# hybrid delta-rule and state-space scan block with routed experts

A Trainium2 kernel in raw Bass, and a series of changes to it. Each change is traced through the code, then its result is given.

Five engine programs run side by side: SP issues most loads, PE the matmuls and transposes, ACT most PSUM copies and the activations, DVE the convolutions and gate arithmetic, and Pool masks, copies and indirect DMAs. After normalisation and the gate projection, a loop over `NM` column tiles projects `hT` into PSUM banks that alternate by `m % 2`. ACT copies each result to a padded buffer and increments `cin`, DVE convolves it, ACT applies silu and increments `silu`, and PE issues `aux` matmuls or transposes into `ps[6]` and `ps[7]`. Sixteen z blocks follow, and then a two-direction scan and a routed expert tail. Many buffers are parts of one `arena`, and counting semaphores alone order the engines.

## The inputs

The reference program's inputs, by name, type and shape:

~~~text
x: float32 [1, 1024, 1024]
c: float32 [1, 1024]
ctx: float32 [1, 256, 1024]
c_ctx: float32 [1024]
ada_w: float32 [1, 1024, 6144]
ada_b: float32 [1, 6144]
norm_g: float32 [1, 4, 1024]
w_in: float32 [1, 1024, 3616]
conv_w: float32 [1, 2560, 3, 3]
conv_b: float32 [1, 2560]
dn_A_log: float32 [1, 2, 4]
dn_dt_bias: float32 [1, 2, 4]
dn_norm_g: float32 [1, 128]
ssm_A_log: float32 [1, 2, 8]
ssm_dt_bias: float32 [1, 2, 8]
ssm_D: float32 [1, 8]
ssm_norm_g: float32 [1, 512]
w_out: float32 [1, 1024, 1024]
router_w: float32 [1, 1024, 16]
exp_w_gate: float32 [1, 16, 1024, 512]
exp_w_up: float32 [1, 16, 1024, 512]
exp_w_down: float32 [1, 16, 512, 1024]
~~~

## The kernel

This version passes the check below. Parts that the changes do not touch are left out, as marked.

~~~python
from contextlib import ExitStack
import concourse.bass as bass
from concourse import mybir
P = 128
F32 = mybir.dt.float32
U32 = mybir.dt.uint32
ALU = mybir.AluOpType
ACT = mybir.ActivationFunctionType
AX = mybir.AxisListType
EPS = 1e-6
NEG = -1.0e30
def hybrid_block(nc, x, c, ctx, c_ctx, ada_w, ada_b, norm_g, w_in, conv_w, conv_b, dn_A_log, dn_dt_bias,
                 dn_norm_g, ssm_A_log, ssm_dt_bias, ssm_D, ssm_norm_g, w_out, router_w,
                 exp_w_gate, exp_w_up, exp_w_down, out):
    T, D = x.shape[1:]
    TC = ctx.shape[1]
    DN_H, DK, SSM_H, SSM_P, SSM_G, GW = 4, 128, 8, 64, 2, 64
    KD = D // P
    NL, NC = T // P, TC // P
    NT = NL + NC
    TA = T + TC
    E_N, F = exp_w_gate.shape[1], exp_w_gate.shape[3]
    KF = F // P
    CAP = 2 * T // E_N
    GR = T // GW
    QK = DN_H * DK
    DI = SSM_H * SSM_P
    CONV_CH = conv_w.shape[1]
    HPG = SSM_H // SSM_G
    OFF_Q, OFF_K, OFF_V, OFF_X = 0, QK, 2 * QK, 3 * QK
    OFF_B, OFF_C = OFF_X + DI, OFF_X + DI + SSM_G * P
    OFF_Z = CONV_CH
    OFF_GATE = OFF_Z + QK + DI
    NGATE = w_in.shape[2] - OFF_GATE
    GD = DN_H + SSM_H
    assert CAP == P and NGATE == 2 * (2 * DN_H + SSM_H) and D == 8 * P and QK == 512 and DI == 512
    z_dram = nc.dram_tensor("z_dram", (NL, P, QK + DI), F32, kind="Internal").ap()
    scan_dram = nc.dram_tensor("scan_dram", (2, NL, P, QK + DI), F32, kind="Internal").ap()
    h2_dram = nc.dram_tensor("h2_dram", (T, D), F32, kind="Internal").ap()
    y_dram = nc.dram_tensor("y_dram", (T, D), F32, kind="Internal").ap()
    with ExitStack() as es:
        def sb(name, shape, dt=F32):
            return es.enter_context(nc.sbuf_tensor(name, shape, dt))
        sems = {}
        def sem(name):
            if name not in sems:
                sems[name] = es.enter_context(nc.semaphore(name))
            return sems[name]
# ... lines 49 to 53 left out
        NV = 2 * KD + 6 * KD + 4 * KD + CONV_CH // P + 1 + DI // P
        vcols = sb("vcols", [P, NV])
        V_C, V_CC, V_AB, V_NG = 0, KD, 2 * KD, 8 * KD
        V_CB, V_DG, V_SG = 12 * KD, 12 * KD + CONV_CH // P, 12 * KD + CONV_CH // P + 1
# ... lines 58 to 71 left out
        G = sb("G", [P, NT, 2, GD])
# ... lines 73 to 79 left out
        def take(n):
            at[0] += n
            assert at[0] <= 47700, at[0]
            return arena[:, at[0] - n:at[0]]
        kT = take(DN_H * TA).rearrange("p (h t) -> p h t", h=DN_H)
        qT = take(DN_H * T).rearrange("p (h t) -> p h t", h=DN_H)
        BT = take(SSM_G * TA).rearrange("p (h t) -> p h t", h=SSM_G)
        CT = take(SSM_G * T).rearrange("p (h t) -> p h t", h=SSM_G)
# ... lines 88 to 94 left out
        ABLK = 4096
# ... lines 96 to 98 left out
        NW = 4
# ... lines 100 to 104 left out
        GP = (GR + 2) * (GW + 2)
# ... lines 106 to 113 left out
        ps = [es.enter_context(nc.psum_tensor(f"ps{i}", [P, 512], F32)) for i in range(8)]
# ... lines 115 to 120 left out
        NAB = 2 * D // 512
        NLB = 4 * D // 512
        LATE = 4
# ... lines 124 to 136 left out
        NM = len(tiles)
        hflat = arena[:, W0:W0 + NT * D]
        beta_f = beta[:].rearrange("p t d h -> p t (d h)")
        eps_d, eps1, eps_q = sb("eps_d", [P, 1]), sb("eps1", [P, 1]), sb("eps_q", [P, 1])
        def n_aux(m):
            return late_before(m + 1) + sum((3 if tl[3] else 2) if tl[1] in "kq" else 3 if tl[1] in "vxB" else 0
                                            for tl in tiles[:m])
        def late_before(m):
            return min(max(m - LATE, 0), NLB)
# ... lines 146 to 156 left out
        Q_G, Q_EG, Q_EGT, Q_WT, Q_W = range(5)
        bank = [{"A": ps[4 * d], "B": ps[4 * d + 1], "C": ps[4 * d + 2], "D": ps[4 * d + 3]} for d in range(2)]
        DN, SM = slice(0, DN_H), slice(DN_H, GD)
        LV = 7
        def heads(ap, h=DN_H):
            return ap.rearrange("p (h n) -> p h n", h=h)
        def flat(ap):
            return ap.rearrange("p h n -> p (h n)")
        def bc(ap, n):
            return ap.unsqueeze(2).to_broadcast([P, ap.shape[1], n])
        def bh(ap, h=DN_H):
            return ap.unsqueeze(1).to_broadcast([P, h, ap.shape[1]])
        def tile_of(lat, t, d):
            n = NL if lat else NC
            return t + (0 if lat else NL) if d == 0 else t * -1 + (n - 1 + (0 if lat else NL))
        def number(lat, t):
            return t + NC if lat else t
        def now(step):
            d, lat, t = step
            return number(lat, t) * 2 + (d + 1)
        def past(step):
            d, lat, t = step
            return number(lat, t) * 2 + (d - 1)
        def now_lat(step):
            return step[2] * 2 + (step[0] + 1)
        def now_lv(step, per, lv):
            d, lat, t = step
            return number(lat, t) * (2 * per) + (d * per + lv)
        def started(step):
            return step[2] * 2 + (step[0] + 1)
        D_LAT = {"sqk": 0, "g8a": 1, "g8b": 2, "sc": 3, "yoff": 4, "ydiag": 5, "st": 6, "kv": 7}
        D_CTX = {"st": 0, "kv": 1}
        def d_before(step, use=None):
# ... lines 190 to 192 left out
            return t * len(D_CTX) + (D_CTX[use] if use else 0)
        def turns(eng, turn):
            turn(None, None, (0, False, 0))
            turn((0, False, 0), None, (1, False, 0))
            for t in range(1, NC):
                turn((1, False, t - 1), (0, False, t - 1), (0, False, t))
                turn((0, False, t), (1, False, t - 1), (1, False, t))
            turn((1, False, NC - 1), (0, False, NC - 1), (0, True, 0))
            turn((0, True, 0), (1, False, NC - 1), (1, True, 0))
            with eng.Fori(0, NL - 1) as t:
                turn((1, True, t), (0, True, t), (0, True, t + 1))
                turn((0, True, t + 1), (1, True, t), (1, True, t + 1))
            turn((1, True, NL - 1), (0, True, NL - 1), None)
            turn(None, (1, True, NL - 1), None)
        def pe_scan(pe):
            mm, tr = nc.tensor.matmul, nc.tensor.transpose
            def rows(out, g):
                for h in range(g.shape[1]):
                    last = tr(out[:, h * P:(h + 1) * P], g[:, h:h + 1].to_broadcast([P, P]), ident[:])
                return last
            def per_head(out, lhsT, rhs):
                for h in range(DN_H):
                    last = mm(out[:, h * P:(h + 1) * P], lhsT[:, h, :], rhs[:, h, :], start=True, stop=True)
                return last
# ... lines 217 to 221 left out
            def g8(step, half):
                d = step[0]
                D = bank_d(step, ("g8a", "g8b")[half])
                rows(D, gs[d][:, Q_G, DN_H + 4 * half:DN_H + 4 * half + 4]).then_inc(sem(f"scan_dps{d}"), 1)
# ... lines 226 to 237 left out
            def pre_b(step):
# ... lines 239 to 244 left out
                if lat:
                    D = bank_d(step, "sqk")
# ... lines 247 to 281 left out
            def scores(step):
                d = step[0]
                D = bank_d(step, "sc")
# ... lines 285 to 288 left out
            def from_state(step):
                d = step[0]
                D = bank_d(step, "yoff")
# ... lines 292 to 295 left out
            def from_chunk(step):
                d = step[0]
                D = bank_d(step, "ydiag")
# ... lines 299 to 303 left out
            def to_state(step):
                d = step[0]
                D = bank_d(step, "st")
# ... lines 307 to 335 left out
            def turn(own, post, pre):
                own_lat = own and own[1]
                for lv in range(1, LV):
                    if own:
                        level_a(own, lv)
                    if lv == 1 and post:
                        post_a(post)
                    if lv == 2 and post:
                        post_b(post)
                    if lv == 3 and post:
                        post_c(post)
                    if lv == 4 and pre:
                        pre_a(pre)
                    if lv == 5 and pre:
                        pre_b(pre)
                    if own:
                        level_b(own, lv)
                    if lv == 1 and own_lat:
                        g8(own, 1)
                    if lv == 2 and own_lat:
                        scores(own)
                    if lv == 3 and own_lat:
                        from_state(own)
                    if lv == 4 and own_lat:
                        from_chunk(own)
                    if lv == 5 and own:
                        to_state(own)
                    if own and lv < LV - 1:
                        level_c(own, lv)
                    if lv == 6 and pre:
                        pre_c(pre)
                        if pre[1]:
                            g8(pre, 0)
            turns(pe, turn)
        def act_scan(act):
# ... lines 371 to 375 left out
            def turn(own, post, pre):
                for lv in range(1, LV):
                    if own and lv < LV - 1:
                        d = own[0]
                        act.wait_ge(sem("scan_yps"), now_lv(own, LV - 2, lv))
                        a(flat(Y[d]), bank[d]["C"][:], ACT.Copy).then_inc(sem("scan_y"), 1)
                    if lv == 1 and own and own[1]:
                        act.wait_ge(sem(f"scan_dread{d}"), d_before(own, "g8b") + 1)
                        a(flat(E8[d]), flat(E8[d]), ACT.Exp).then_inc(sem("scan_e8"), 1)
                    if lv == 1 and post:
                        d = post[0]
                        act.wait_ge(sem("scan_vn"), now(post))
                        a(flat(X[d]), bank[d]["B"][:], ACT.Copy).then_inc(sem("scan_vnc"), 1)
                    if lv == 2 and post and post[1]:
                        d = post[0]
                        act.wait_ge(sem("scan_o"), now_lat(post))
                        act.wait_ge(sem(f"ost_out{d}"), post[2] * 16 + 16)
                        a(ost[d][:, 0:QK], bank[d]["A"][:], ACT.Copy).then_inc(sem("scan_oc"), 1)
                    if lv == 4 and pre:
                        d, lat, t = pre
                        act.wait_ge(sem("scan_diff"), now(pre))
                        a(flat(E[d]), flat(E[d]), ACT.Exp).then_inc(sem("scan_eexp"), 1)
                        if lat or t > 0:
                            act.wait_ge(sem("scan_ks"), past(pre))
                        a(flat(kgT[d]), bank[d]["A"][:], ACT.Exp).then_inc(sem("scan_egrow"), 1)
                    if lv == 6 and pre:
                        d = pre[0]
                        act.wait_ge(sem("scan_xps"), now(pre))
                        a(flat(X[d]), bank[d]["A"][:], ACT.Copy).then_inc(sem("scan_x"), 1)
            turns(act, turn)
        def dve_scan(dve, link):
# ... lines 407 to 413 left out
            def d_full(step, use):
                dve.wait_ge(sem(f"scan_dps{step[0]}"), d_before(step, use) + 1)
                return bank[step[0]]["D"]
# ... lines 417 to 422 left out
            def g8(step, half):
                d = step[0]
                D = d_full(step, ("g8a", "g8b")[half])
                diff(d, E8[d][:, 4 * half:4 * half + 4, :], D, DN_H + 4 * half).then_inc(sem(f"scan_dread{d}"), 1)
# ... lines 427 to 440 left out
            def pre_c(step):
                d = step[0]
                dve.wait_ge(sem("scan_y0a"), now(step))
                v.tensor_tensor(Y[d], Y[d], bh(ident[:]), ALU.add).then_inc(sem("scan_y0"), 1)
                if step[1]:
                    D = d_full(step, "sqk")
# ... lines 447 to 468 left out
            def scores(step):
                d = step[0]
                D = d_full(step, "sc")
# ... lines 472 to 476 left out
            def from_state(step):
                d, lat, t = step
                D = d_full(step, "yoff")
# ... lines 480 to 482 left out
            def from_chunk(step):
                d = step[0]
                D = d_full(step, "ydiag")
# ... lines 486 to 488 left out
            def to_state(step):
                d = step[0]
                D = d_full(step, "st")
# ... lines 492 to 499 left out
            def post_c(step):
                d = step[0]
                D = d_full(step, "kv")
                dve.wait_ge(sem("scan_sg"), now(step))
                v.tensor_tensor(S[d], S[d], heads(D[:]), ALU.add).then_inc(sem(f"scan_dread{d}"), 1)
            def turn(own, post, pre):
                own_lat = own and own[1]
                for lv in range(1, LV):
                    if own:
                        level_a(own, lv)
                    if lv == 2 and own_lat:
                        g8(own, 1)
                    if lv == 3 and own_lat:
                        scores(own)
                    if lv == 4 and own_lat:
                        from_state(own)
                    if lv == 5 and own_lat:
                        from_chunk(own)
                    if lv == 6 and own:
                        to_state(own)
                    if lv == 6 and pre:
                        pre_c(pre)
                    if own:
                        level_b(own, lv)
                    if lv == 1 and post:
                        post_a(post)
                    if lv == 3 and post:
                        post_c(post)
                    if lv == 4 and pre:
                        pre_a(pre)
                    if lv == 5 and pre:
                        pre_b(pre)
                    if lv == 6 and pre:
                        pre_d(pre)
            turns(dve, turn)
        def pool_scan(pool):
            p = nc.gpsimd
            def turn(own, post, pre):
                if post:
                    d = post[0]
                    pool.wait_ge(sem("scan_ks"), now(post))
                    if post[1]:
                        pool.wait_ge(sem("scan_o"), now_lat(post))
                    p.tensor_tensor(S[d], S[d], bc(gs[d][:, Q_EGT, DN], P), ALU.mult).then_inc(sem("scan_sg"), 1)
                if pre:
                    d, lat, t = pre
                    ti = tile_of(lat, t, d)
                    if post:
                        pool.wait_ge(sem(f"scan_dread{d}"), d_before(post, "kv"))
                        pool.wait_ge(sem("scan_sg"), now(post))
                    p.tensor_copy(gs[d].rearrange("p q g -> p (q g)"),
                                  pack[:, bass.ds(ti, 1), d, :, :].rearrange("p a q g -> p (a q g)"))\
                        .then_inc(sem("scan_gs"), 1)
                    p.tensor_copy(kTs[d], kT[:, :, bass.ds(ti * P, P)]).then_inc(sem("scan_kst"), 1)
                    if lat:
                        p.tensor_copy(BTs[d], BT[:, :, bass.ds(ti * P, P)])
                        p.tensor_copy(CTs[d], CT[:, :, bass.ds(ti * P, P)])
                    p.tensor_copy(flat(Bts[d]), Btok[:, bass.ds(ti, 1), :].rearrange("p a n -> p (a n)"))\
                        .then_inc(sem("scan_cst"), 1)
                if own:
                    d, lat, t = own
                    if lat:
                        pool.wait_ge(sem(f"scan_dps{d}"), d_before(own, "yoff") + 1)
                    elif t == 0 and d == 0:
                        pool.wait_ge(sem("state0"), 4)
                    p.tensor_tensor(hs[d], hs[d], bc(gs[d][:, Q_EGT, SM], SSM_P), ALU.mult).then_inc(sem("scan_hg"), 1)
                if pre:
                    d, lat, t = pre
                    pool.wait_ge(sem("scan_gs"), now(pre))
                    pool.wait_ge(sem("scan_eexp"), now(pre))
                    p.tensor_tensor(E[d], E[d], bc(gs[d][:, Q_W, DN], P), ALU.mult).then_inc(sem("scan_ebeta"), 1)
                    xt = xtok[:, bass.ds(tile_of(lat, t, d), 1), :].rearrange("p a (h n) -> p (a h) n", h=SSM_H)
                    p.tensor_tensor(xdt[d], xt, bc(gs[d][:, Q_W, SM], SSM_P), ALU.mult)
                    p.tensor_tensor(xw[d], xt, bc(gs[d][:, Q_WT, SM], SSM_P), ALU.mult).then_inc(sem("scan_xst"), 1)
                    pool.wait_ge(sem("scan_egrow"), now(pre))
                    if lat:
                        p.tensor_tensor(qgT[d], qT[:, :, bass.ds(tile_of(lat, t, d) * P, P)], kgT[d], ALU.mult)\
                            .then_inc(sem("scan_qg"), 1)
                    pool.wait_ge(sem("scan_kst"), now(pre))
                    p.tensor_tensor(kgT[d], kTs[d], kgT[d], ALU.mult).then_inc(sem("scan_kg"), 1)
            pool.wait_ge(sem("pack"), 2)
            pool.wait_ge(sem("zps"), 2 * NL)
            for i in range(2):
                pool.wait_ge(sem(f"z_out{i}"), 16 * NL)
            p.memset(zero, 0.0).then_inc(sem("zero"), 1)
            turns(pool, turn)
        def sp_scan(sp_):
            for d in range(2):
                sp_.sem_inc(sem(f"ost_out{d}"), 16)
            y_zero_t = y_dram.rearrange("(t p) d -> t p d", p=P)
            sp_.wait_ge(sem("zero"), 1)
            for t in range(NL):
                for h in range(2):
                    sp_.dma_start(y_zero_t[t, :, h * 512:(h + 1) * 512], zero).then_inc(sem("y_zero"), 16)
            with sp_.Fori(0, NL - 1) as t:
                for d in range(2):
                    scan_store(sp_, d, t)
# ... lines 597 to 633 left out
        NX = 4
# ... lines 635 to 642 left out
        wg_e = exp_w_gate.rearrange("a e (k p) n -> (a e) p k n", p=P)
        wu_e = exp_w_up.rearrange("a e (k p) n -> (a e) p k n", p=P)
        wd_e = exp_w_down.rearrange("a e (k p) n -> (a e) p k n", p=P)
        h2_t = h2_dram.rearrange("(t p) d -> t p d", p=P)
        y_t = y_dram.rearrange("(t p) d -> t p d", p=P)
        out_t = out.rearrange("a (t p) d -> (a t) p d", p=P)
        N_SCAN = NC * len(D_CTX) + NL * len(D_LAT)
        ORD = [NL // 2 - 1 - t // 2 if t % 2 == 0 else NL // 2 + t // 2 for t in range(NL)]
        def scan_over(eng):
            eng.wait_ge(sem("y_zero"), 32 * NL)
            for d in range(2):
                eng.wait_ge(sem(f"scan_dread{d}"), N_SCAN)
                eng.wait_ge(sem("scan_oc"), 2 * (NL + 1))
                eng.wait_ge(sem(f"ost_out{d}"), 16 * (NL + 1))
        def sp_tail(sp_):
            sp_.wait_ge(sem("scan_kst"), 2 * NT)
            sp_.wait_ge(sem("scan_qg"), 2 * NL)
            for d in range(2):
                sp_.wait_ge(sem(f"scan_dps{d}"), d_before((d, True, NL - 1), "sqk") + 1)
# ... lines 662 to 690 left out
            for e in range(E_N):
                if e == 1:
                    sp_.wait_ge(sem("logit"), NL)
                    sp_.wait_ge(sem("y_zero"), 32 * NL)
                if e >= 2:
                    sp_.wait_ge(sem("down"), e - 1)
# ... lines 697 to 705 left out
        def pe_tail(pe):
# ... lines 707 to 764 left out
            tr(ps[0][:, 0:E_N], topf, ident[0:E_N, 0:E_N])
            tr(ps[0][:, E_N:2 * E_N], topv, ident[0:E_N, 0:E_N]).then_inc(sem("topT"), 1)
            pe.wait_ge(sem("idx"), 2)
            def xs_transposed(e):
# ... lines 769 to 800 left out
        def act_tail(act):
            a = nc.scalar.activation
            scan_over(act)
            def sqrt_of(src, dst, n, name, c):
                a(dst, src, ACT.Sqrt, scale=1.0 / n, bias=eps1[:]).then_inc(sem(name), c)
# ... lines 806 to 867 left out
            for h in range(2):
                a(affT[:, h * 512:(h + 1) * 512], ps[2 + h][0:E_N, :], ACT.Copy).then_inc(sem("affT"), 1)
            for e in range(E_N + 1):
                if e < E_N:
# ... lines 872 to 878 left out
                if e >= 1:
                    s = (e - 1) % 2
                    act.wait_ge(sem("hidps"), e)
                    a(hidT[s], heads(ps[4][:]), ACT.Copy).then_inc(sem("hidT"), 1)
                if e < E_N:
                    s = e % 2
                    act.wait_ge(sem("gu"), e + 1)
                    a(hid[s], ps[2][:], ACT.Silu).then_inc(sem("sg"), 1)
            for t in range(NL):
                act.wait_ge(sem(f"tile_in{t // 2}"), 64)
# ... lines 889 to 994 left out
        def pool_tail(pool):
            p = nc.gpsimd
            scan_over(pool)
            for t in range(NL):
                pool.wait_ge(sem("h2"), t + 1)
                pool.dma_start(h2_t[ORD[t]], h2[t % 2]).then_inc(sem(f"h2_out{t % 2}"), 16)
            pool.wait_ge(sem("idx"), 2)
            for i in range(2):
                pool.wait_ge(sem(f"h2_out{i}"), 16 * NL // 2)
            pool.wait_ge(sem("y_zero"), 32 * NL)
            def gather(e):
                p.indirect_dma_start(xs[e % NX], None, h2_dram,
                                     bass.IndirectOffsetOnAxis(ap=idxT[:, e:e + 1], axis=0))\
                    .then_inc(sem(f"xs_in{e % NX}"), 16)
            for e in range(NX):
                gather(e)
            for e in range(E_N):
                if 1 <= e <= E_N - NX:
                    pool.wait_ge(sem("xsps"), e)
                    gather(e + NX - 1)
                pool.wait_ge(sem("ye"), e + 1)
                if e >= 1:
                    pool.wait_ge(sem("y_sc"), 16 * e)
                p.indirect_dma_start(y_dram, bass.IndirectOffsetOnAxis(ap=idxT[:, e:e + 1], axis=0), ye[e % 2], None,
                                     compute_op=ALU.add).then_inc(sem("y_sc"), 16)
# ... lines 1020 to 1033 left out
        def late_load(b):
            nc.sync.dma_start(lring[b % 2], ada_k[:, :, (NAB + b) * 512:(NAB + b + 1) * 512])\
                .then_inc(sem(f"late_in{b % 2}"), 16)
        @block.sync
        def _(sp_):
# ... lines 1039 to 1047 left out
            for t in range(NT):
                src = x_t[t] if t < NL else ctx_t[t - NL]
                sp_.dma_start(xall[:, t, :], src).then_inc(sem(f"tile_in{t // 2}"), 16)
            sp_.dma_start(wring[0][:, :, 0:NGATE], w_k[:, :, OFF_GATE:OFF_GATE + NGATE]).then_inc(sem("w_in0"), 16)
            for m in range(NM):
                s = (m + 1) % NW
                if m + 1 >= NW:
                    sp_.wait_ge(sem("w_used"), m + 1 - NW + 1)
                col = tiles[m][0]
                sp_.dma_start(wring[s], w_k[:, :, col:col + P]).then_inc(sem(f"w_in{s}"), 16)
                if NW - 1 <= m < NW + 1:
                    late_load(m - NW + 1)
                elif 2 <= m - NW - 1 < NLB:
                    b = m - NW - 1
                    sp_.wait_ge(sem("aux_used"), n_aux(b - 2 + LATE - 1) + 1)
                    late_load(b)
            for i in range(NM + 1, NM + 1 + NW):
                s = i % NW
                sp_.wait_ge(sem("w_used"), i - NW + 1)
                sp_.dma_start(wring[s], w_k[:, :, OFF_Z + s * P:OFF_Z + (s + 1) * P]).then_inc(sem(f"w_in{s}"), 16)
            sp_.wait_ge(sem("conv"), NM)
            sp_.wait_ge(sem("silu"), NM)
            sp_.dma_start(wz1, w_k[:, :, OFF_Z + 512:OFF_Z + 1024]).then_inc(sem("wz_in"), 16)
            sp_scan(sp_)
            sp_tail(sp_)
        def arrived(eng, m):
            s = (m + 1) % NW
            eng.wait_ge(sem(f"w_in{s}"), 16 * ((m + 1) // NW + 1))
        @block.gpsimd
        def _(pool):
            nc.gpsimd.memset(ident[:], 0.0).then_inc(sem("c1"), 1)
            nc.gpsimd.memset(ones[:], 1.0).then_inc(sem("c1"), 1)
            nc.gpsimd.memset(neg_mask[:], 0.0).then_inc(sem("c1"), 1)
# ... lines 1081 to 1112 left out
            assert n == N_C1[0]
            for m in range(NM):
                kind, i, has_ctx = tiles[m][1:]
                if kind in "kq":
                    n_kq = i + 1 if kind == "k" else DN_H + i + 1
                    dst = {"k": kT, "q": qT}[kind][:, i, :]
                    pool.wait_ge(sem("nrm_rec"), n_kq)
                    nc.gpsimd.tensor_tensor(dst, dst, ctmp[:, 0:TA if has_ctx else T], ALU.mult)\
                        .then_inc(sem("nrm_mul"), 1)
            pool_scan(pool)
            pool_tail(pool)
        NXG = (NL + 3) // 4 + 1
        XG = [(0, 4), (4, 4), (8, 2)]
        assert NL == 8 and NC == 2
        def parts_of(m):
            return [(0, 512), (512, 512)] + ([(1024, TC)] if tiles[m][3] else [])
        def n_kq(m):
            return sum(tl[1] in "kq" for tl in tiles[:m])
        @block.tensor
        def _(pe):
            pe.wait_ge(sem("c1"), N_C1[0])
            pe.wait_ge(sem("small_in"), 16 * len(small))
            nc.tensor.transpose(ps[0][:, 0:NV], vrows, ident[0:NV, 0:NV]).then_inc(sem("vT"), 1)
            nc.tensor.matmul(ps[1][:, 0:56], ones[0:1, :], srow[0:1, :], start=True, stop=True)\
                .then_inc(sem("vT"), 1)
            pe.wait_ge(sem("silu_c"), 2)
# ... lines 1139 to 1148 left out
            for j in range(2 * KD):
                last = nc.tensor.transpose(ps[1][:, 2 * j:2 * j + 2], mrow[:, j * P:(j + 1) * P], ident[0:2, 0:2])
            last.then_inc(sem("vT"), 1)
            n = 0
            for t0, nt in XG:
                pe.wait_ge(sem("xn"), t0 + nt)
                for k in range(KD):
                    if n >= 4:
                        pe.wait_ge(sem("hT"), n - 3)
                    for i in range(nt):
                        last = nc.tensor.transpose(ps[4 + n % 4][:, i * P:(i + 1) * P],
                                                   xall[:, t0 + i, k * P:(k + 1) * P], ident[:])
                    last.then_inc(sem("xT"), 1)
                    n += 1
            pe.wait_ge(sem("hT"), n)
            pe.wait_ge(sem("w_in0"), 16)
            for t in range(NT):
                for k in range(KD):
                    last = nc.tensor.matmul(ps[3][:, t * NGATE:(t + 1) * NGATE], hT[:, k, t * P:(t + 1) * P],
                                            wring[0][:, k, 0:NGATE], start=(k == 0), stop=(k == KD - 1))
            last.then_inc(sem("w_used"), 1)
            aux = 0
            for m in range(NM + 1):
                if m < NM:
                    arrived(pe, m)
                    if m >= 2:
                        pe.wait_ge(sem("cin"), m - 1)
                    if m == 1:
                        pe.wait_ge(sem("graw"), 1)
                    for gi, (o, w) in enumerate(parts_of(m)):
                        for k in range(KD):
                            last = nc.tensor.matmul(ps[3 * (m % 2) + gi][:, 0:w], wring[(m + 1) % NW][:, k, :],
                                                    hT[:, k, o:o + w], start=(k == 0), stop=(k == KD - 1))
                    last.then_inc(sem("w_used"), 1)
                if m == 0:
                    pe.wait_ge(sem("logg"), 1)
                    for d in range(2):
                        nc.tensor.matmul(ps[7][:, d * NT * GD:(d + 1) * NT * GD], cum_mask[:, d, :],
                                         ga[:, :, d, :], start=True, stop=True)
                    nc.tensor.matmul(ps[7][:, 240:480], ones[:], ga[:].rearrange("p t d g -> p (t d g)"),
                                     start=True, stop=True).then_inc(sem("Gps"), 1)
                if late_before(m + 1) > late_before(m):
                    b = m - LATE
                    pe.wait_ge(sem("late"), b + 1)
                    pe.wait_ge(sem("aux_used"), aux - 1)
                    for q in range(4):
                        last = nc.tensor.matmul(ps[6 + aux % 2][:, q:q + 1], lring[b % 2][:, 0, q * P:(q + 1) * P],
                                                ones[:, 0:1], start=True, stop=True)
                    last.then_inc(sem("aux"), 1)
                    aux += 1
                if m >= 1:
                    kind, i, has_ctx = tiles[m - 1][1:]
                    pe.wait_ge(sem("silu"), m)
                    if m == 1:
                        pe.wait_ge(sem("Gev"), 2)
                    if kind in "kq":
                        for o, w in parts_of(m - 1):
                            if aux >= 2:
                                pe.wait_ge(sem("aux_used"), aux - 1)
                            nc.tensor.matmul(ps[6 + aux % 2][:, 0:w], ones[:], ctmp[:, o:o + w],
                                             start=True, stop=True).then_inc(sem("aux"), 1)
                            aux += 1
                    elif kind in "vxB":
                        src = BT[:, i, :] if kind == "B" else ctmp
                        for t0, nt in XG:
                            if aux >= 2:
                                pe.wait_ge(sem("aux_used"), aux - 1)
                            for q in range(nt):
                                last = nc.tensor.transpose(ps[6 + aux % 2][:, q * P:(q + 1) * P],
                                                           src[:, (t0 + q) * P:(t0 + q + 1) * P], ident[:])
                            last.then_inc(sem("aux"), 1)
                            aux += 1
            pe.wait_ge(sem("cin"), NM)
            for zb in range(2 * NL):
                if zb == 0:
                    for i in range(NW):
                        arrived(pe, NM + i)
                if zb == NL:
                    pe.wait_ge(sem("wz_in"), 16)
                if zb >= 4:
                    pe.wait_ge(sem("zsb"), zb - 3)
                t = zb % NL
                for k in range(KD):
                    w = wz0[:, :, k, :] if zb < NL else wz1[:, k, :].rearrange("p (s n) -> p s n", s=NW)
                    last = nc.tensor.matmul(ps[zb % 4][:].rearrange("p (s n) -> p s n", s=NW),
                                            hT[:, k, t * P:(t + 1) * P], w, start=(k == 0), stop=(k == KD - 1))
                last.then_inc(sem("zps"), 1)
            pe_scan(pe)
            pe_tail(pe)
        @block.scalar
        def _(act):
            act.dma_start(taps[:], taps_k).then_inc(sem("taps_in"), 16)
            act.dma_start(rw[:], rw_k).then_inc(sem("taps_in"), 16)
            act.wait_ge(sem("vcols"), 2)
            for j, v0 in enumerate((V_C, V_CC)):
                nc.scalar.activation(silu_c[:, :, j], vcols[:, v0:v0 + KD], ACT.Silu).then_inc(sem("silu_c"), 1)
            for t in range(NT):
                act.wait_ge(sem(f"tile_in{t // 2}"), 32)
                nc.scalar.activation(hflat[:, t * D:(t + 1) * D], xall[:, t, :], ACT.Square,
# ... lines 1248 to 1252 left out
            n = 0
            for t0, nt in XG:
                j = 0 if t0 < NL else 1
                for k in range(KD):
                    act.wait_ge(sem("xT"), n + 1)
                    nc.scalar.activation(hT[:, k, t0 * P:(t0 + nt) * P], ps[4 + n % 4][:, 0:nt * P], ACT.Identity,
                                         bias=mods[:, k, j:j + 1], scale=gain1[:, k, j:j + 1])\
                        .then_inc(sem("hT"), 1)
                    n += 1
            act.wait_ge(sem("gabs"), 2)
            nc.scalar.activation(beta_f, beta_f, ACT.Exp).then_inc(sem("gexp"), 1)
            nc.scalar.activation(gb[:], gb[:], ACT.Exp).then_inc(sem("gexp"), 1)
            nc.scalar.activation(gneg[:], sbc[:, 24:48].rearrange("p (d g) -> p d g", d=2), ACT.Exp)\
                .then_inc(sem("gexp"), 1)
            act.wait_ge(sem("gln"), 1)
            nc.scalar.activation(eG[:], G[:], ACT.Ln).then_inc(sem("gln_out"), 1)
            act.wait_ge(sem("Gev"), 3)
            nc.scalar.activation(eG[:], G[:], ACT.Exp).then_inc(sem("eG"), 1)
            nc.scalar.activation(eGt[:], gb[:], ACT.Exp).then_inc(sem("eG"), 1)
            nc.scalar.activation(wtail[:], ga[:], ACT.Exp).then_inc(sem("eG"), 1)
            aux = 0
            for m in range(NM + 1):
                if late_before(m + 1) > late_before(m):
                    act.wait_ge(sem("aux"), aux + 1)
                    j = 2 * KD + 4 * (m - LATE)
                    nc.scalar.activation(mods[:, j:j + 4, 0], ps[6 + aux % 2][:, 0:4], ACT.Copy)\
                        .then_inc(sem("aux_used"), 1)
                    aux += 1
                if m >= 1:
# ... lines 1282 to 1290 left out
                    if kind in "kq":
                        ins.then_inc(sem("silu_kq"), 1)
                        act.wait_ge(sem("silu_kq"), n_kq(mm) + 1)
                        ins = nc.scalar.activation(ctmp[:, 0:w], dst, ACT.Square)
                    ins.then_inc(sem("silu"), 1)
                    if kind in "kq":
                        f = 1.0 if kind == "k" else float(DK)
                        eb = eps1 if kind == "k" else eps_q
                        for o, ww in parts_of(mm):
                            act.wait_ge(sem("aux"), aux + 1)
                            nc.scalar.activation(ctmp[:, o:o + ww], ps[6 + aux % 2][:, 0:ww], ACT.Sqrt, scale=f,
                                                 bias=eb[:]).then_inc(sem("aux_used"), 1)
                            aux += 1
                    elif kind in "vxB":
                        for t0, nt in XG:
                            act.wait_ge(sem("aux"), aux + 1)
                            dstt = {"v": vtok, "x": xtok, "B": Btok}[kind]
                            nc.scalar.activation(dstt[:, t0:t0 + nt, i * P:(i + 1) * P],
                                                 ps[6 + aux % 2][:, 0:nt * P].rearrange("p (t c) -> p t c", c=P),
                                                 ACT.Copy).then_inc(sem("aux_used"), 1)
                            aux += 1
                if m < NM:
                    act.wait_ge(sem("w_used"), m + 2)
                    if m == 0:
                        act.wait_ge(sem("pad"), 4)
                    if m >= 2:
                        act.wait_ge(sem("conv"), m - 1)
                    for gi in range(2):
                        last = nc.scalar.activation(
                            cin_l[m % 2][:, 1 + 8 * gi:9 + 8 * gi, 1:1 + GW],
                            ps[3 * (m % 2) + gi][:].rearrange("p (r c) -> p r c", c=GW), ACT.Copy)
                    if tiles[m][3]:
                        last = nc.scalar.activation(cin_c[m % 2][:, 1:1 + TC], ps[3 * (m % 2) + 2][:, 0:TC],
                                                    ACT.Copy)
                    last.then_inc(sem("cin"), 1)
            for zb in range(2 * NL):
                act.wait_ge(sem("zps"), zb + 1)
                if zb >= 2:
                    act.wait_ge(sem(f"z_out{zb % 2}"), 16 * (zb // 2))
                nc.scalar.activation(zst[zb % 2], ps[zb % 4][:], ACT.Silu).then_inc(sem("zsb"), 1)
                act.wait_ge(sem("zsb"), zb + 1)
                act.dma_start(z_dram[zb % NL, :, (zb // NL) * 512:(zb // NL + 1) * 512], zst[zb % 2])\
                    .then_inc(sem(f"z_out{zb % 2}"), 16)
            act_scan(act)
            act_tail(act)
        @block.vector
        def _(dve):
            chain = [0]
            def link(ins):
                chain[0] += 1
                ins.then_inc(sem("dve_chain"), 1)
                dve.wait_ge(sem("dve_chain"), chain[0])
# ... lines 1343 to 1358 left out
                                 vcols[:, V_AB:V_AB + 2 * KD].unsqueeze(2).to_broadcast([P, 2 * KD, 2]), ALU.add))
            v.scalar_tensor_tensor(gain1[:], mods[:, KD:2 * KD, :], 1.0,
                                   vcols[:, V_NG:V_NG + KD].unsqueeze(2).to_broadcast([P, KD, 2]),
                                   ALU.add, ALU.mult).then_inc(sem("gain1"), 1)
            for t in range(NT):
                dve.wait_ge(sem("rms"), t + 1)
                link(v.reciprocal(rstd[:, t:t + 1], rstd[:, t:t + 1]))
                v.tensor_scalar(xall[:, t, :], xall[:, t, :], rstd[:, t:t + 1], None, ALU.mult)\
                    .then_inc(sem("xn"), 1)
            dve.wait_ge(sem("w_used"), 1)
            v.tensor_copy(gates[:], ps[3][:, 0:NT * NGATE].rearrange("p (t g) -> p t g", g=NGATE))\
                .then_inc(sem("graw"), 1)
            dve.wait_ge(sem("graw"), 1)
            v.scalar_tensor_tensor(beta_f, gates[:, :, 0:2 * DN_H], -1.0, gates[:, :, 0:2 * DN_H],
                                   ALU.mult, ALU.min).then_inc(sem("gabs"), 1)
            for d in range(2):
                a0, t0 = 2 * DN_H + d * DN_H, 4 * DN_H + d * SSM_H
                for g0, n, c0 in ((0, DN_H, a0), (DN_H, SSM_H, t0)):
                    ins = v.tensor_tensor(ga[:, :, d, g0:g0 + n], gates[:, :, c0:c0 + n],
                                          sbc[:, d * GD + g0:d * GD + g0 + n].unsqueeze(1).to_broadcast([P, NT, n]),
                                          ALU.add)
            link(ins)
            gaf, gbf, Gf, eGf, eGtf, spf = (a[:].rearrange("p t d g -> p (t d g)") for a in (ga, gb, G, eG, eGt, sp))
            v.scalar_tensor_tensor(gbf, gaf, -1.0, gaf, ALU.mult, ALU.min).then_inc(sem("gabs"), 1)
            dve.wait_ge(sem("gexp"), 3)
            link(v.scalar_tensor_tensor(gates[:, :, 0:2 * DN_H], gates[:, :, 0:2 * DN_H], 0.0, beta_f,
                                        ALU.is_ge, ALU.max))
            link(v.tensor_scalar(beta_f, beta_f, 1.0, None, ALU.add))
            link(v.reciprocal(beta_f, beta_f))
            link(v.tensor_tensor(beta_f, beta_f, gates[:, :, 0:2 * DN_H], ALU.mult))
            v.tensor_scalar(Gf, gbf, 1.0, None, ALU.add).then_inc(sem("gln"), 1)
            dve.wait_ge(sem("gln_out"), 1)
            link(v.tensor_scalar(Gf, Gf, -1.0, None, ALU.add))
            link(v.tensor_scalar(eGtf, Gf, 0.0, None, ALU.is_equal))
            v.tensor_tensor(Gf, Gf, eGtf, ALU.add)
            link(v.tensor_tensor(eGf, eGf, eGtf, ALU.add))
            link(v.reciprocal(Gf, Gf))
            link(v.tensor_tensor(Gf, Gf, eGf, ALU.mult))
            link(v.tensor_tensor(Gf, Gf, gbf, ALU.mult))
            link(v.scalar_tensor_tensor(spf, gaf, 0.0, Gf, ALU.max, ALU.add))
            v.scalar_tensor_tensor(ga[:].rearrange("p t d g -> p t (d g)"), sp[:].rearrange("p t d g -> p t (d g)"),
                                   -1.0, gneg[:].rearrange("p d g -> p (d g)").unsqueeze(1)
                                   .to_broadcast([P, NT, 2 * GD]), ALU.mult, ALU.mult).then_inc(sem("logg"), 1)
            dve.wait_ge(sem("Gps"), 1)
            v.tensor_copy(G[:], ps[7][:, 0:240].rearrange("p (d t g) -> p t d g", d=2, g=GD)).then_inc(sem("Gev"), 1)
            v.tensor_copy(gbf, ps[7][:, 240:480]).then_inc(sem("Gev"), 1)
            dve.wait_ge(sem("Gev"), 2)
            v.tensor_tensor(gaf, gbf, Gf, ALU.subtract).then_inc(sem("Gev"), 1)
            dve.wait_ge(sem("eG"), 3)
            v.tensor_tensor(wtail[:, :, :, 0:DN_H], wtail[:, :, :, 0:DN_H], beta[:], ALU.mult).then_inc(sem("wtail"), 1)
            v.tensor_tensor(wtail[:, :, :, DN_H:GD], wtail[:, :, :, DN_H:GD], sp[:, :, :, DN_H:GD], ALU.mult)\
                .then_inc(sem("wtail"), 1)
            dve.wait_ge(sem("taps_in"), 32)
            for m in range(NM + 1):
                if m >= 1 and tiles[m - 1][1] in "kq":
                    w = TA if tiles[m - 1][3] else T
                    dve.wait_ge(sem("aux_used"), n_aux(m))
                    v.reciprocal(ctmp[:, 0:w], ctmp[:, 0:w]).then_inc(sem("nrm_rec"), 1)
                if m == NM:
                    break
                col, kind, i, has_ctx = tiles[m]
                tp = taps[:, col // P, :]
                acc = cacc[m % 2]
                accg = acc[:, 0:T].rearrange("p (r c) -> p r c", c=GW)
                dve.wait_ge(sem("cin"), m + 1)
                if m >= 2:
                    dve.wait_ge(sem("silu"), m - 1)
                if has_ctx:
                    link(v.tensor_scalar(acc[:, T:TA], cin_c[m % 2][:, 0:TC], tp[:, 3:4], None, ALU.mult))
# ... lines 1428 to 1448 left out
            dve.wait_ge(sem("nrm_mul"), 2 * DN_H)
            dve.wait_ge(sem("aux_used"), n_aux(NM))
            dve.wait_ge(sem("wtail"), 2)
            for d in range(2):
# ... lines 1453 to 1458 left out
def kernel(**inputs):
# ... lines 1460 to 1467 left out
    args = [nc.dram_tensor(n, arrays[n].shape, mybir.dt.from_np(arrays[n].dtype), kind="ExternalInput").ap()
            for n in names]
    out = nc.dram_tensor("out", arrays["x"].shape, F32, kind="ExternalOutput").ap()
# ... lines 1471 to 1474 left out
~~~

## The check

Each version is built for the chip and then run in the instruction-level simulator with its race detector on. The run must end, and the outputs must be finite and agree with the reference within bounds. A version can fail by a data race (a PSUM bank conflict among them), a semaphore race, a deadlock, NaN or inf, wrong values, a read of memory that it has not written, or a refusal by the build. The simulator fills memory that was never written with NaN and refuses most reads of bytes that still belong to an earlier tile.

## Change 1, to the kernel above

This one passes the check and is taken as given; a later change starts from it.

~~~diff
--- before.py
+++ after.py
@@ -1121,7 +1121,7 @@
                         .then_inc(sem("nrm_mul"), 1)
             pool_scan(pool)
             pool_tail(pool)
-        NXG = (NL + 3) // 4 + 1
+        zbank = (ps[0], ps[1], ps[2], ps[6])
         XG = [(0, 4), (4, 4), (8, 2)]
         assert NL == 8 and NC == 2
         def parts_of(m):
@@ -1162,11 +1162,16 @@
                     n += 1
             pe.wait_ge(sem("hT"), n)
             pe.wait_ge(sem("w_in0"), 16)
+            for gi, (o, w) in enumerate(parts_of(0)):
+                for k in range(KD):
+                    last = nc.tensor.matmul(ps[3 + gi][0:NGATE, 0:w], wring[0][:, k, 0:NGATE], hT[:, k, o:o + w],
+                                            start=(k == 0), stop=(k == KD - 1))
+            last.then_inc(sem("w_used"), 1)
+            pe.wait_ge(sem("graw"), 1)
             for t in range(NT):
-                for k in range(KD):
-                    last = nc.tensor.matmul(ps[3][:, t * NGATE:(t + 1) * NGATE], hT[:, k, t * P:(t + 1) * P],
-                                            wring[0][:, k, 0:NGATE], start=(k == 0), stop=(k == KD - 1))
-            last.then_inc(sem("w_used"), 1)
+                last = nc.tensor.transpose(ps[7][:, t * NGATE:(t + 1) * NGATE], ctmp[0:NGATE, t * P:(t + 1) * P],
+                                           ident[0:NGATE, 0:NGATE])
+            last.then_inc(sem("Gps"), 1)
             aux = 0
             for m in range(NM + 1):
                 if m < NM:
@@ -1198,7 +1203,8 @@
                     aux += 1
                 if m >= 1:
                     kind, i, has_ctx = tiles[m - 1][1:]
-                    pe.wait_ge(sem("silu"), m)
+                    if kind != "C":
+                        pe.wait_ge(sem("silu"), m)
                     if m == 1:
                         pe.wait_ge(sem("Gev"), 2)
                     if kind in "kq":
@@ -1218,7 +1224,8 @@
                                                            src[:, (t0 + q) * P:(t0 + q + 1) * P], ident[:])
                             last.then_inc(sem("aux"), 1)
                             aux += 1
-            pe.wait_ge(sem("cin"), NM)
+            pe.wait_ge(sem("cin"), NM - 1)
+            pe.wait_ge(sem("aux_used"), n_aux(NM))
             for zb in range(2 * NL):
                 if zb == 0:
                     for i in range(NW):
@@ -1230,7 +1237,7 @@
                 t = zb % NL
                 for k in range(KD):
                     w = wz0[:, :, k, :] if zb < NL else wz1[:, k, :].rearrange("p (s n) -> p s n", s=NW)
-                    last = nc.tensor.matmul(ps[zb % 4][:].rearrange("p (s n) -> p s n", s=NW),
+                    last = nc.tensor.matmul(zbank[zb % 4][:].rearrange("p (s n) -> p s n", s=NW),
                                             hT[:, k, t * P:(t + 1) * P], w, start=(k == 0), stop=(k == KD - 1))
                 last.then_inc(sem("zps"), 1)
             pe_scan(pe)
@@ -1259,6 +1266,10 @@
                                          bias=mods[:, k, j:j + 1], scale=gain1[:, k, j:j + 1])\
                         .then_inc(sem("hT"), 1)
                     n += 1
+            act.wait_ge(sem("w_used"), 1)
+            for gi, (o, w) in enumerate(parts_of(0)):
+                last = nc.scalar.activation(ctmp[0:NGATE, o:o + w], ps[3 + gi][0:NGATE, 0:w], ACT.Copy)
+            last.then_inc(sem("graw"), 1)
             act.wait_ge(sem("gabs"), 2)
             nc.scalar.activation(beta_f, beta_f, ACT.Exp).then_inc(sem("gexp"), 1)
             nc.scalar.activation(gb[:], gb[:], ACT.Exp).then_inc(sem("gexp"), 1)
@@ -1323,11 +1334,12 @@
                         last = nc.scalar.activation(cin_c[m % 2][:, 1:1 + TC], ps[3 * (m % 2) + 2][:, 0:TC],
                                                     ACT.Copy)
                     last.then_inc(sem("cin"), 1)
+            act.wait_ge(sem("silu"), NM)
             for zb in range(2 * NL):
                 act.wait_ge(sem("zps"), zb + 1)
                 if zb >= 2:
                     act.wait_ge(sem(f"z_out{zb % 2}"), 16 * (zb // 2))
-                nc.scalar.activation(zst[zb % 2], ps[zb % 4][:], ACT.Silu).then_inc(sem("zsb"), 1)
+                nc.scalar.activation(zst[zb % 2], zbank[zb % 4][:], ACT.Silu).then_inc(sem("zsb"), 1)
                 act.wait_ge(sem("zsb"), zb + 1)
                 act.dma_start(z_dram[zb % NL, :, (zb // NL) * 512:(zb // NL + 1) * 512], zst[zb % 2])\
                     .then_inc(sem(f"z_out{zb % 2}"), 16)
@@ -1365,10 +1377,10 @@
                 link(v.reciprocal(rstd[:, t:t + 1], rstd[:, t:t + 1]))
                 v.tensor_scalar(xall[:, t, :], xall[:, t, :], rstd[:, t:t + 1], None, ALU.mult)\
                     .then_inc(sem("xn"), 1)
-            dve.wait_ge(sem("w_used"), 1)
-            v.tensor_copy(gates[:], ps[3][:, 0:NT * NGATE].rearrange("p (t g) -> p t g", g=NGATE))\
+            dve.wait_ge(sem("Gps"), 1)
+            v.tensor_copy(gates[:], ps[7][:, 0:NT * NGATE].rearrange("p (t g) -> p t g", g=NGATE))\
                 .then_inc(sem("graw"), 1)
-            dve.wait_ge(sem("graw"), 1)
+            dve.wait_ge(sem("graw"), 2)
             v.scalar_tensor_tensor(beta_f, gates[:, :, 0:2 * DN_H], -1.0, gates[:, :, 0:2 * DN_H],
                                    ALU.mult, ALU.min).then_inc(sem("gabs"), 1)
             for d in range(2):
@@ -1399,7 +1411,7 @@
             v.scalar_tensor_tensor(ga[:].rearrange("p t d g -> p t (d g)"), sp[:].rearrange("p t d g -> p t (d g)"),
                                    -1.0, gneg[:].rearrange("p d g -> p (d g)").unsqueeze(1)
                                    .to_broadcast([P, NT, 2 * GD]), ALU.mult, ALU.mult).then_inc(sem("logg"), 1)
-            dve.wait_ge(sem("Gps"), 1)
+            dve.wait_ge(sem("Gps"), 2)
             v.tensor_copy(G[:], ps[7][:, 0:240].rearrange("p (d t g) -> p t d g", d=2, g=GD)).then_inc(sem("Gev"), 1)
             v.tensor_copy(gbf, ps[7][:, 240:480]).then_inc(sem("Gev"), 1)
             dve.wait_ge(sem("Gev"), 2)
~~~

## Change 2, to the kernel above

~~~diff
--- before.py
+++ after.py
@@ -1259,6 +1259,10 @@
                                          bias=mods[:, k, j:j + 1], scale=gain1[:, k, j:j + 1])\
                         .then_inc(sem("hT"), 1)
                     n += 1
+            act.wait_ge(sem("w_used"), 1)
+            for gi, (o, w) in enumerate(parts_of(0)):
+                last = nc.scalar.activation(ctmp[0:NGATE, o:o + w], ps[3 + gi][0:NGATE, 0:w], ACT.Copy)
+            last.then_inc(sem("graw"), 1)
             act.wait_ge(sem("gabs"), 2)
             nc.scalar.activation(beta_f, beta_f, ACT.Exp).then_inc(sem("gexp"), 1)
             nc.scalar.activation(gb[:], gb[:], ACT.Exp).then_inc(sem("gexp"), 1)
~~~

The change adds ACT copies from `ps[3]`, `ps[4]` and `ps[5]` to `ctmp[0:NGATE]`, the last of which increments `graw`. Two things are to be checked: whether every PSUM column that these copies read has been written, and whether each wait for `graw` at 1 still follows DVE's copy into `gates` now that two engines increment it.

The gate matmuls fill `ps[3][:, 0:NT * NGATE]`, which is 10 * 32 = 320 columns, while the first new copy reads 512. The other 192 get nothing from those matmuls. `ps[4]` and `ps[5]` hold 512 columns from the `xall` transposes. Besides what the columns contain, the read of the bank itself is unordered.

ACT issues that copy after `act.wait_ge(sem("w_used"), 1)`. DVE issues `v.tensor_copy(gates[:], ps[3][:, 0:NT * NGATE]...)` after `dve.wait_ge(sem("w_used"), 1)`. One PE increment releases both, and neither waits for the other. ACT reads partitions 0 to 31 and DVE 0 to 127, so both use bank 3 in the first quadrant. The Trainium skill's PSUM page counts two engines reading one bank and quadrant at the same time as a collision, mostly with wrong data on the chip.

`graw` is a second fault: ACT's increment alone satisfies PE's wait at `m == 1` and DVE's wait at 1, without DVE's copy being complete. Neither wait can pass before one of the two copies is done, and the same `w_used` increment releases both copies, so the unordered reads of `ps[3]` are met first.

Verdict: it fails with a data race.

Result: the version failed with a data race.

~~~text
PsumBankConflict: PSUM bank conflict (core 0): Activation READ(ps3) and the earlier DVE READ(ps3) both use PSUM bank 3, partitions 0-31, and nothing orders them: the earlier instruction is DVE instruction #36 and engine Activation is only synchronized with DVE instructions through #35. Two engines may not access one 2048-byte PSUM bank within the same 32-partition quadrant at the same time, reads included and whether or not their bytes overlap (here partitions 0-127 on DVE and 0-31 on Activation): the bank is one single-ported RAM per partition and the hardware does not arbitrate. On trn2 the NEFF runs to completion and NRT reports TRAINIUM_NC_ERROR_TYPE_PSUM_COLLISION (NRT_EXEC_COMPLETED_WITH_ERR, code 1004), a colliding read can return corrupted data and a colliding Activation or DVE write is mostly dropped; measured for every pairing of a PE write, an Activation read or write and a DVE read or write in one block, clean across quadrants and across banks. Order the two with a semaphore wait, or put them on different banks. (neuron-cc's scheduler fences such pairs, in a pass concourse does not run; Tile serializes the accesses to each PSUM bank.)
[cut]
~~~

## Change 3, on top of change 1

~~~diff
--- before.py
+++ after.py
@@ -1203,8 +1203,7 @@
                     aux += 1
                 if m >= 1:
                     kind, i, has_ctx = tiles[m - 1][1:]
-                    if kind != "C":
-                        pe.wait_ge(sem("silu"), m)
+                    pe.wait_ge(sem("silu"), m)
                     if m == 1:
                         pe.wait_ge(sem("Gev"), 2)
                     if kind in "kq":
~~~

The change makes PE wait for `silu` at `m` after every tile, where it had skipped that wait for kind `C`. Two things are to be checked: whether ACT can bring `silu` to `NM` without anything that PE issues after this wait, and whether `silu` rises exactly once per tile, kind `C` included, so that the count `m` names the intended tile.

ACT raises `silu` to `m` in its iteration `m`. One iteration earlier it waits for `w_used` at `m + 1`: PE has made one gate increment and one for each of tiles 0 to `m - 1`, so the count is reached before this wait. The `aux` groups of tile `m - 2` come from PE's iteration `m - 1`, and a late matmul of iteration `m` stands above the new wait. DVE's convolution of tile `m - 1` asks for `cin` at `m` and, from the third tile on, `silu` at `m - 2`. For `m = NM` no tile matmul is left to issue, and after a kind `C` wait PE issues no `aux` work for that tile. ACT needs nothing from beyond the wait.

In ACT's loop `ins.then_inc(sem("silu"), 1)` stands under `if m >= 1`, outside the kind tests. For k and q, `ins` is rebound to the Square and the earlier activation increments `silu_kq` instead. That branch runs for `m` from 1 to `NM`, giving `NM` increments, the `m`-th for tile `m - 1`. PE takes `kind` from `tiles[m - 1]`, so the counts name the same tile.

Verdict: it passes the check.

Result: the version passed the check.

## Change 4, to the kernel above

~~~diff
--- before.py
+++ after.py
@@ -1218,7 +1218,8 @@
                                                            src[:, (t0 + q) * P:(t0 + q + 1) * P], ident[:])
                             last.then_inc(sem("aux"), 1)
                             aux += 1
-            pe.wait_ge(sem("cin"), NM)
+            pe.wait_ge(sem("cin"), NM - 1)
+            pe.wait_ge(sem("aux_used"), n_aux(NM))
             for zb in range(2 * NL):
                 if zb == 0:
                     for i in range(NW):
~~~

The change has PE wait, ahead of the z matmuls, for `cin` at `NM - 1` and `aux_used` at `n_aux(NM)` in place of `cin` at `NM`. Two things are to be checked: whether ACT's reads of the last tile's banks are ordered before the z matmuls into `ps[0]` to `ps[3]`, and whether `aux_used` reaches `n_aux(NM)` without anything PE issues afterwards.

The z matmuls write `ps[zb % 4]`. Four blocks each of k, q, v and x and two each of B and C make 20 tiles, so tile 19 uses no bank outside `ps[3]` to `ps[5]` and shares `ps[3]` with `zb == 3`. `cin` at 19 covers the copies of tiles 0 to 18, and with them the last use of `ps[0]` to `ps[2]`, but not tile 19. PE's iteration `m = NM` has already passed `pe.wait_ge(sem("silu"), m)` at 20. ACT makes that increment in its iteration 20, after tile 19's copies at the end of iteration 19, and the Trainium skill's TensorE page calls ACT's queue strict FIFO. Tile 19's silu also takes DVE's convolution of that tile, which follows `dve.wait_ge(sem("cin"), m + 1)`, there a wait for 20. So `ps[3]` has been read out too.

`n_aux(NM)` is `late_before(NM + 1)`, equal to 8, plus three or two parts for each k or q tile and three for each v, x or B tile. PE's loop issues one `aux` increment for each of these before the new wait, and ACT answers each with one `aux_used`. The count is reached with no help from the z matmuls.

Verdict: it passes the check.

Result: the version passed the check.
